# A change to a kernel

A Trainium2 kernel in raw Bass. Each change is traced through the code before it is run; then its result is given, and at the end why.

## The inputs

From the reference program:

~~~python
D_MODEL = 1024
BATCH = 1
SEQ = 512
DEPTH = 2
CTX_LEN = 256
GRID_W = 64
MIX_W = D_MODEL
FOURIER_W = MIX_W // 4
FOURIER_GROUPS = 4
FOURIER_GD = FOURIER_W // FOURIER_GROUPS
POOL_W = MIX_W // 4
POOL_WINDOWS = (2, 4, 8, 16)
POOL_GD = POOL_W // len(POOL_WINDOWS)
ATTN_W = MIX_W - FOURIER_W - POOL_W
QK_DIM = 64
V_DIM = 2 * QK_DIM
N_HEADS = ATTN_W // V_DIM
QK_W = N_HEADS * 2 * QK_DIM
Q_BLOCK = 128
ROPE_THETA = 10000.0
EPS = 1e-6
A_OFF = 0
B_OFF = A_OFF + FOURIER_W
Q_OFF = B_OFF + POOL_W
K_OFF = Q_OFF + QK_W
V_OFF = K_OFF + QK_W
G_OFF = V_OFF + ATTN_W
IN_W = G_OFF + MIX_W
HEAD_DIM = 128
RET_HEADS = D_MODEL // (2 * HEAD_DIM)
RET_DK = HEAD_DIM
RET_DV = HEAD_DIM
HGRN_HEADS = D_MODEL // (2 * HEAD_DIM)
HGRN_DK = HEAD_DIM
HGRN_DV = HEAD_DIM
RET_WIDTH = RET_HEADS * RET_DV
HGRN_WIDTH = HGRN_HEADS * HGRN_DV
MIX_WIDTH = RET_WIDTH + HGRN_WIDTH
RET_QK_W = RET_HEADS * RET_DK
HGRN_QK_W = HGRN_HEADS * HGRN_DK
IN_COLS = sum(SPLIT_SIZES)
D_FF = 2816
def setup_inputs(seed=0):
    out = dict(first_inputs(seed))
    for name, value in second_inputs(seed + 1).items():
        if name != "x":
            out[name + "_2"] = value
    return out
def setup_inputs(seed=0):
    import zlib
    import numpy as np
    out = dict(_drawn_inputs(seed))
    spreads = {}
    factors = {'norm_g': 3.99,
     'qk_norm_g': 8.0,
     'lam_vecs': 4.487,
     'subln_g': 7.383,
     'ret_norm_w_2': 26.189,
     'hgrn_norm_w_2': 27.146,
     'hgrn_lb_logits_2': 8.0,
     'norm1_w_2': 6.784,
     'norm2_w_2': 7.677,
     'ada_b_2': 3.791,
     'conv_b_2': 47.022,
     'final_norm_w_2': 7.33}
    for name, (base, spread) in spreads.items():
        noise = np.random.default_rng([zlib.crc32(name.encode()), seed]).standard_normal(out[name].shape)
        drawn = base * np.exp(spread * noise) if base else spread * noise
        out[name] = jnp.asarray(drawn.astype(out[name].dtype))
    for name, factor in factors.items():
        out[name] = (out[name] * factor).astype(out[name].dtype)
    return out
~~~

## The kernel

This version passes the check below. Parts that the changes do not touch are left out, as marked.

~~~python
import math
from collections import namedtuple
import numpy as np
import concourse.bass as bass
from concourse import mybir
F32 = mybir.dt.float32
F32R = mybir.dt.float32r
BF16 = mybir.dt.bfloat16
I32 = mybir.dt.int32
ALU = mybir.AluOpType
ACT = mybir.ActivationFunctionType
AX = mybir.AxisListType.X
P = 128
D = 1024
KT = D // P
TX = 512
TC = 256
TA = TX + TC
EPS = 1e-6
GRID_W = 64
QK = 64
# ... lines 22 to 24 left out
LEVELS = (1, 2, 4, 8, 16, 32, 64)
SLOT = FFH * P
MOD_COLS = 512
# ... lines 28 to 30 left out
HALVES = (slice(0, QK), slice(QK, P))
# ... lines 32 to 35 left out
RQ, RK, RV, RG, HQ, HF, HI, HG = range(0, 32, 4)
# ... lines 37 to 57 left out
    for which, name in enumerate(("w_pool", "w_fourier")):
# ... lines 59 to 73 left out
    half = np.kron(np.eye(2), np.ones((QK, QK)))
# ... lines 75 to 122 left out
    for half in LEVELS:
# ... lines 124 to 162 left out
class Kernel:
    def __init__(self, nc, dram):
        self.nc, self.dram = nc, dram
        self.sem = Signals(*(nc.alloc_semaphore(name) for name in SIGNALS))
# ... lines 167 to 177 left out
    def place(self, name, shape, dt=F32, at=None):
# ... lines 179 to 200 left out
        self.ps = self.nc.alloc_psum_tensor("ps", [P, 8, 512], F32)
    def place_first(self):
        low = self.lower
# ... lines 204 to 218 left out
        self.proj_r = self.place("proj_rounded", [P, 18, TA], F32R, at=room)
# ... lines 220 to 227 left out
        self.a_q = [self.place(f"a_q{m}", [P, TA], F32R) for m in (0, 1)]
        self.a_khi = [self.place(f"a_khi{m}", [P, TA], F32R) for m in (0, 1)]
# ... lines 230 to 238 left out
        self.conditions = self.place("conditions", [P, 2, D])
        self.f_cw = self.place("f_cw", [P, 2, 2, P])
        self.mod_places = [self.place_mods("in", room + 16 * 3072, 1, self.conditions),
                           self.place_mods("out", low + 40960, 1, self.conditions)]
# ... lines 243 to 288 left out
    def modulation(self, l, first, n=1):
# ... lines 290 to 292 left out
    def column(self, name, k=0, n=1):
        return self.cols[:, self.col[name] + k:self.col[name] + k + n]
    def weight_tile(self, name, l, n, first=0, k=KT):
        return self.dram[name][l].rearrange("(k p) n -> p k n", p=P)[:, first:first + k, n * P:(n + 1) * P]
    def plan_tiles(self):
        self.tiles, self.stage_tiles, s = [], {}, self.sem
# ... lines 299 to 306 left out
        for l in (0, 1):
            bank = 1
            for n in (*range(TILE_Q), *heads, *range(TILE_G, TILE_G + KT)):
                parts = []
                for first, count in LENGTHS[0 if TILE_K <= n < TILE_G else l]:
                    bank = 1 - bank
# ... lines 313 to 317 left out
        for l in (0, 1):
            heads = [tile + r for r in range(HEADS) for tile in (RQ, RK, RV)]
            for i, n in enumerate((*range(HF, HI), *range(HQ, HF), *range(HI, HG), *heads, *range(RG, HQ), *range(HG, 32))):
# ... lines 321 to 323 left out
            for half in (0, 1):
                for i in range(FFH):
                    for j, name in enumerate(("w_gate_2", "w_val_2")):
                        add(("ffn", l, half), i, KT, 1, self.weight_tile(name, l, half * FFH + i), h2, only_x(j), "v")
# ... lines 328 to 332 left out
        for u, t in enumerate(self.tiles):
            done, read, free = [], [], []
            for p, (bank, _, _) in enumerate(t.parts):
                if p + 1 < len(t.parts):
                    halves += 1
                    done.append((s.x_used, halves))
                else:
                    done.append((s.weight_used, u + 1))
                counts[t.evac] += 1
                read.append((s.evacuated_a if t.evac == "a" else s.evacuated_v, counts[t.evac]))
                free.append(occupant.get(bank))
                occupant[bank] = read[-1]
            for table, entry in ((self.part_done, done), (self.part_read, read), (self.bank_free, free)):
                table.append(entry)
            self.evacuated.append(read[-1])
        self.buffers, self.landed, self.load_after, loads = [], [], [], [0, 0, 0]
        second = self.stage_tiles["in2", 0][0]
        for u, t in enumerate(self.tiles):
            v, depth = (u - second, 2) if t.ring else (u, 3)
# ... lines 352 to 355 left out
            self.landed.append((self.weight_landed[slot], loads[slot]))
            self.load_after.append(None if v < depth else (s.weight_split, u - 1) if t.ring else (s.weight_used, u - 2))
    def last_tile(self, stage):
        return self.stage_tiles[stage][-1]
    def plan_chunks(self):
        self.chunks, self.chunks_done = {}, {}
        done, turns, landed, last = 0, {}, [0, 0], {}
        def beside(stage, i, place, source, conditions, outs):
            nonlocal done
            turn = turns[place] = turns.get(place, -1) + 1
            buffer = turn % len(self.mod_places[place][1])
            landed[buffer] += 16
            self.chunks.setdefault((stage, i), []).append(Chunk(place, buffer, (self.mod_landed[buffer], landed[buffer]),
                                                                last.get(buffer, 0), done, source, conditions, outs))
            done += len(outs)
            last[buffer] = self.chunks_done[stage] = done
        def first(stage, i, l, n, rows):
            place = ("in", "out").index(stage[0])
            beside(stage, i, place, self.dram["w_mod_turned"][l, n * P:(n + 1) * P, :], 2,
                   [(v, self.mod1[:, l, v, n:n + 1], self.column("b_mod", 24 * l + n)) for v in rows])
        n = 0
# ... lines 377 to 404 stand in the diff
    k.vector_steps += 1
    k.nc.vector.wait_ge(k.sem.vector_step, k.vector_steps)
def load_tile(k, u):
    t, sync = k.tiles[u], k.nc.sync
    if k.load_after[u]:
        sync.wait_ge(*k.load_after[u])
    sync.dma_start(k.buffers[u][0].rearrange("p (k n) -> p k n", k=t.k), t.source).then_inc(k.landed[u][0], 16)
def round_tile(k, u):
    raw, hi, _ = k.buffers[u]
    k.nc.scalar.wait_ge(*k.landed[u])
    if u >= 2:
        k.nc.scalar.wait_ge(k.sem.weight_used, u - 1)
    k.nc.scalar.activation(hi, raw, ACT.Copy).then_inc(k.sem.weight_rounded, 1)
# ... lines 418 to 421 left out
def multiply_rows(k, u, p, rows, ready=None, after=None):
    t, tensor = k.tiles[u], k.nc.tensor
    _, hi, lo = k.buffers[u]
    bank, first, count = t.parts[p]
# ... lines 426 to 429 left out
    for q in rows:
        if ready:
            ready(q)
        cut = slice(q * P, (q + 1) * P)
        for n, (w, x) in enumerate(((hi, t.pair[0]), (hi, t.pair[1]), (lo, t.pair[0]))):
            last = tensor.matmul(k.ps[:, bank, 0:count], w[:, cut], x[q][:, first:first + count],
                                 start=(q == 0 and n == 0), stop=(q == t.k - 1 and n == 2))
        if q == t.k - 1:
            last.then_inc(k.part_done[u][p][0], 1)
        if after:
            after(q)
# ... lines 441 to 455 stand in the diff
        split_tile(k, u)
def linear_tensor(k, stage, ready=None):
    for i, u in enumerate(k.stage_tiles[stage]):
        multiply_tile(k, u, ready if i == 0 else None)
def linear_scalar(k, stage, then, evacuate=None, conditions=None):
    own = k.stage_tiles[stage]
# ... lines 462 to 482 stand in the diff
    vector.wait_ge(*c.landed)
    for n, (v, out, bias) in enumerate(c.outs):
        if c.done + n:
            vector.wait_ge(k.sem.mod_done, c.done + n)
        vector.tensor_tensor_reduce(out=products[:, :], in0=w[c.buffer][:, :], in1=conditions[:, v, :], scale=1.0,
# ... lines 488 to 493 stand in the diff
    for v in rows:
        row = k.mod_places[place][0][:, v, :]
        k.nc.scalar.activation(row, row, ACT.Silu).then_inc(k.sem.condition_ready, 1)
# ... lines 497 to 504 left out
def norm_tensor(k, call, t):
# ... lines 506 to 508 left out
        last = tensor.matmul(k.ps[:, 6, q:q + 1], k.ssq[:, q * P:(q + 1) * P], k.ones[:, 0:1], start=True, stop=True)
    last.then_inc(s.norm_summed, 1)
    tensor.wait_ge(s.norm_inverted, call + 1)
    for q in range(t // P):
        over = k.roots[:, q:q + 1].broadcast_to([P, P])
        last = tensor.matmul(k.banks(4, t)[:, q * P:(q + 1) * P], over, k.ident, start=True, stop=True)
# ... lines 515 to 527 left out
def norm_root(k, call, t):
    scalar = k.nc.scalar
    scalar.wait_ge(k.sem.norm_summed, call + 1)
    scalar.activation(k.roots[:, 0:t // P], k.ps[:, 6, 0:t // P], ACT.Sqrt, bias=k.eps[:, 0:1],
                      scale=1.0 / D).then_inc(k.sem.norm_rooted, 1)
# ... lines 533 to 551 left out
        for first, count, gain, shift in segments:
# ... lines 553 to 578 left out
        for first, count, gain, shift in segments:
# ... lines 580 to 621 left out
def place_of(k, i, cut=slice(0, TA)):
    return k.proj[:, i, cut]
def key_place(k, h, cut=slice(0, TA)):
    return k.proj[:, 4 + 3 * h, cut]
def query_place(k, h, cut=slice(0, TA)):
# ... lines 627 to 649 left out
def fourier_tensor(k, l, s):
# ... lines 651 to 658 left out
    if s in (6, 9):
        g = (6, 9).index(s)
        tensor.wait_ge(*k.evacuated[k.stage_tiles["in", l][g]])
# ... lines 662 to 700 left out
    n, tensor, (first, length, g) = k.sem, k.nc.tensor, pool_parts(l)[m]
# ... lines 702 to 705 left out
def rope_tensor(k, l, h, r):
    n, tensor, at, own = k.sem, k.nc.tensor, HEADS * l + h, k.stage_tiles["in", l]
    if r in (0, 5):
# ... lines 709 to 714 left out
        for c in range((TA, SPAN[l])[j] // P):
# ... lines 716 to 744 left out
def keys_of(j):
    return (0, TA) if j < TX // P else (TX, TC)
def score_view(k, count):
    return k.banks(2, 2 * TA).rearrange("p (m n) -> p m n", m=2)[:, :, 0:count]
def score_tensor(k, l, h, j):
    n, tensor, at = k.sem, k.nc.tensor, unit(l, h, j)
    first, count = keys_of(j)
    cut = slice(j * P, (j + 1) * P)
# ... lines 753 to 755 left out
        tensor.wait_ge(n.a_prepared_v, 4 * head)
        tensor.wait_ge(n.a_prepared_g, 2 * head)
    if h == j == 0:
# ... lines 759 to 775 stand in the diff
    for h, j in scored_at(l, s - 5):
        at, (first, count) = unit(l, h, j), keys_of(j)
        tensor.wait_ge(n.p_moved, at + 1)
        if j == 0:
            tensor.wait_ge(n.v_copied, 2 * (HEADS * l + h) + 2)
        chunks = range(first // P, (first + count) // P)
        for c in chunks:
            last = tensor.matmul(k.ps[:, 6, 2 * P:3 * P], value_blocks(k, h)[:, c, :], k.a_pt[:, c, :],
                                 start=(c == chunks[0]), stop=(c == chunks[-1]))
        last.then_inc(n.headed, 1)
    for h, j in scored_at(l, s - 4):
        at, (first, count) = unit(l, h, j), keys_of(j)
# ... lines 788 to 798 left out
def norm_heads_tensor(k, l, s):
    for heads, _, summed, _, spread in HEAD_GROUPS:
# ... lines 801 to 816 left out
        last = tensor.matmul(k.ps[:, 7, at:at + 1], k.head_sq[h % 2][:, c * P:(c + 1) * P], k.ones[:, 0:1], start=True,
                             stop=True)
    last.then_inc(n.head_summed, 1)
def spread_first_head(k, l, h, p, bank):
    n, tensor, (first, count) = k.sem, k.nc.tensor, LENGTHS[l][p]
# ... lines 822 to 824 left out
    for c in range(count // P):
        at = 6 * (h % 2) + first // P + c
        last = tensor.matmul(k.ps[:, bank, c * P:(c + 1) * P], k.head_roots[:, at:at + 1].broadcast_to([P, P]), k.ident,
                             start=True, stop=True)
    last.then_inc(n.head_spread, 1)
def first_scalar(k, l):
    own = k.stage_tiles["in", l]
    for s in range(STEPS):
        i = s // 4
        if s % 4 == 2 and len(k.tiles[own[i]].parts) == 2:
            first_evacuate(k, l, i, 0)
        if s % 4 == 0:
# ... lines 837 to 844 stand in the diff
            pool_scalar(k, l, s - 23)
        h, r = head_at(s, 21, 12)
        if h is not None:
# ... lines 848 to 855 left out
def first_evacuate(k, l, i, p):
    n, scalar, u = k.sem, k.nc.scalar, k.stage_tiles["in", l][i]
    t = k.tiles[u]
    bank, first, count = t.parts[p]
    product, cut = k.ps[:, bank, 0:count], slice(first, first + count)
# ... lines 861 to 863 left out
    elif i >= 16:
        if p == 0:
            if GATE_AT[i - 16] < 16:
                scalar.wait_ge(n.headed, unit(l, (GATE_AT[i - 16] - 4) // 3, QUERIES[l] - 1) + 1)
            elif i == 22:
                scalar.wait_ge(n.mod_done, k.chunks_done["in", l])
        scalar.activation(place_of(k, GATE_AT[i - 16], cut), product, ACT.Tanh, scale=0.5).then_inc(n.gate_curved, 1)
    else:
# ... lines 872 to 875 left out
        else:
# ... lines 877 to 882 left out
            scalar.activation(place_of(k, i, cut), product, ACT.Copy,
                              scale=k.column("qk_norm_g", 2 * l + 1 - kind)).then_inc(n.evacuated_a, 1)
def fourier_scalar(k, l, s):
# ... lines 886 to 903 left out
    if l == 0 and s in (18, 19):
# ... lines 905 to 907 left out
        scalar.activation(k.f_bx[:, g, :, 0:TC], k.ps[:, 5 + g, :].rearrange("p (c n) -> p c n", c=2), ACT.Copy).then_inc(
            n.f_moved, 1)
    if l == 0 and s in (21, 22):
        g = s - 21
        scalar.wait_ge(n.f_product, 2 + g + 1)
        scalar.activation(place_of(k, g, C_), k.ps[:, 3 + g, 0:TC], ACT.Copy).then_inc(n.f_stored, 1)
def pool_scalar(k, l, m):
    if m >= 2 * parts_of(l):
        return
    n, scalar, (first, length, g) = k.sem, k.nc.scalar, pool_parts(l)[m]
    scalar.wait_ge(n.pool_product, 4 * l + m + 1)
    scalar.activation(place_of(k, 2 + g, slice(first, first + length)), k.ps[:, (2, 5, 6, 3)[m], 0:length], ACT.Copy,
                      scale=k.column("pool_scale", 2 * l + g)).then_inc(n.pool_stored, 1)
# ... lines 921 to 924 left out
        count = 2 * (TA, SPAN[l])[j] // P
# ... lines 926 to 938 left out
def prepare_scalar(k, l, h, r):
    n, scalar, at = k.sem, k.nc.scalar, HEADS * l + h
    if r == 0:
        scalar.wait_ge(n.k_scaled, 2 * at + 2)
        if h:
            scalar.wait_ge(n.scored, unit(l, h, 0))
        else:
            scalar.wait_ge(n.f_stored, 4 * l + 2 * parts_of(l))
        for m in (0, 1):
            scalar.activation(k.a_khi[m][HALVES[1 - m], :], key_place(k, h)[HALVES[m], :], ACT.Copy).then_inc(
                n.a_prepared_a, 1)
    if r == 1:
        scalar.wait_ge(n.qk_roped, 2 * at + 2)
        for m in (0, 1):
            scalar.activation(k.a_q[m][HALVES[m], 0:SPAN[l]], query_place(k, h)[HALVES[m], 0:SPAN[l]], ACT.Copy).then_inc(
                n.a_prepared_a, 1)
def attention_scalar(k, l, s):
    n, scalar = k.sem, k.nc.scalar
    for h, j in scored_at(l, s - 5):
        at = unit(l, h, j)
        scalar.wait_ge(n.headed, at + 1)
        scalar.activation(query_place(k, h, slice(j * P, (j + 1) * P)), k.ps[:, 6, 2 * P:3 * P], ACT.Copy).then_inc(
            n.head_stored, 1)
    for h, j in scored_at(l, s - 4):
        at, (first, count) = unit(l, h, j), keys_of(j)
# ... lines 964 to 969 left out
        at, (first, count) = unit(l, h, j), keys_of(j)
# ... lines 971 to 978 left out
def norm_heads_scalar(k, l, s):
    for g, (heads, squared, _, rooted, _) in enumerate(HEAD_GROUPS):
# ... lines 981 to 985 left out
def square_first_head(k, l, h):
# ... lines 987 to 993 left out
    scalar.activation(k.head_sq[h % 2][:, 0:SPAN[l]], query_place(k, h, slice(0, SPAN[l])), ACT.Square).then_inc(
# ... lines 995 to 1002 left out
def round_row(k, l, row):
    n, scalar, t = k.sem, k.nc.scalar, SPAN[l]
    scalar.wait_ge(n.row_gated, KT * l + row + 1)
    scalar.activation(k.proj_r[:, GATE_AT[row], 0:t], k.proj[:, VALUE_AT[row], 0:t], ACT.Copy).then_inc(n.row_high, 1)
def first_vector(k, l):
    own = k.stage_tiles["in", l]
    k.nc.vector.wait_ge(k.sem.rope_landed, 16)
    for s in range(STEPS):
# ... lines 1011 to 1023 left out
        if h is not None:
            prepare_vector(k, l, h, r)
        for h, j in scored_at(l, s):
            maxima_vector(k, l, h, j)
# ... lines 1028 to 1038 stand in the diff
    bank, first, count = k.tiles[u].parts[p]
    vector.wait_ge(n.gate_curved, KT * parts_of(0) * l + parts_of(l) * (i - 16) + p + 1)
    place = place_of(k, GATE_AT[i - 16], slice(first, first + count))
    vector.scalar_tensor_tensor(place, place, 1.0, k.ps[:, bank, 0:count], ALU.add, ALU.mult).then_inc(n.evacuated_v, 1)
def pool_vector(k, l, m):
# ... lines 1044 to 1046 left out
    first, length, g = pool_parts(l)[m]
    cut, edge = slice(first, first + length), 16
    low, high, whole = slice(0, 64), slice(64, P), slice(0, P)
    vector.wait_ge(*k.evacuated[k.stage_tiles["in", l][2 + g]])
# ... lines 1051 to 1057 left out
    sums = [(1, 0, -1, 0, 7, whole), (2, 1, -1, 1, 6, high if g == 0 else whole)]
    if g == 1:
        sums += [(1, 2, -2, 2, 4, whole), (2, 1, -4, 4, 0, high)]
# ... lines 1061 to 1064 left out
    for rows, src in ((low, 1), (high, 2)):
# ... lines 1066 to 1071 left out
        last = vector.tensor_tensor(mean[rows, g, cut], mean[rows, g, cut], pad[rows, 0, edge:edge + length], ALU.subtract)
# ... lines 1073 to 1081 left out
        count = 2 * SPAN[l] // P
# ... lines 1083 to 1090 left out
        place, sines = (key_place, query_place)[j](k, h, X_), k.ssq[:, X_]
# ... lines 1092 to 1099 left out
        first, count = LENGTHS[0][j]
        place = key_place(k, h, slice(first, first + count))
# ... lines 1102 to 1104 left out
def prepare_vector(k, l, h, r):
    n, vector, at, t = k.sem, k.nc.vector, HEADS * l + h, SPAN[l]
    if r == 0:
        vector.wait_ge(n.k_scaled, 2 * at + 2)
        if h:
            vector.wait_ge(n.scored, unit(l, h, 0))
        else:
            vector.wait_ge(n.f_stored, 4 * l + 2 * parts_of(l))
        for m in (0, 1):
            own = HALVES[m]
            vector.tensor_copy(k.a_khi[m][own, :], key_place(k, h)[own, :]).then_inc(n.a_prepared_v, 1)
# ... lines 1116 to 1122 left out
def maxima_vector(k, l, h, j):
    n, vector, at = k.sem, k.nc.vector, unit(l, h, j)
    st = k.a_st[:, at % 2, :]
    vector.wait_ge(n.scored, at + 1)
# ... lines 1127 to 1132 left out
    count = keys_of(j)[1]
# ... lines 1134 to 1141 left out
    for g, (heads, _, summed, rooted, spread) in enumerate(HEAD_GROUPS):
# ... lines 1143 to 1155 left out
        last = vector.scalar_tensor_tensor(k.head_roots[:, at:at + blocks], k.ps[:, 7, at:at + blocks], 1.0 / P,
                                           k.head_eps[:, at:at + blocks], ALU.mult, ALU.add)
# ... lines 1158 to 1162 left out
def scale_first_head(k, l, h, p, bank):
    n, vector, (first, count) = k.sem, k.nc.vector, LENGTHS[l][p]
    vector.wait_ge(n.head_spread, spread_place(l, h, p) + 1)
    value = query_place(k, h, slice(first, first + count))
    vector.scalar_tensor_tensor(value, value, k.small[:, 8 + l:9 + l], k.ps[:, bank, 0:count], ALU.mult, ALU.mult).then_inc(
        n.head_scaled, 1)
def gate_row(k, l, row):
    n, vector, t, u = k.sem, k.nc.vector, SPAN[l], k.stage_tiles["in", l][16 + row]
# ... lines 1171 to 1178 left out
def first_gpsimd(k, l):
    own = k.stage_tiles["in", l]
# ... lines 1181 to 1188 left out
def prepare_gpsimd(k, l, h, splits, rows):
# ... lines 1190 to 1194 left out
    for m in (0, 1):
        own = HALVES[m]
        gpsimd.wait_ge(n.a_prepared_v, 4 * at + m + 1)
        gpsimd.tensor_tensor(k.proj_r[own, 4 + 3 * h, :], key_place(k, h)[own, :], k.a_khi[m][own, :].bitcast(F32),
                             ALU.subtract).then_inc(n.a_prepared_g, 1)
        gpsimd.wait_ge(n.a_prepared_g, 2 * at + m + 1)
def rest_of_row(k, l, row):
    n, gpsimd, t = k.sem, k.nc.gpsimd, SPAN[l]
    gpsimd.wait_ge(n.row_high, KT * l + row + 1)
    gpsimd.tensor_tensor(k.proj_r[:, VALUE_AT[row], 0:t], k.proj[:, VALUE_AT[row], 0:t],
                         k.proj_r[:, GATE_AT[row], 0:t].bitcast(F32), ALU.subtract).then_inc(n.row_low, 1)
def first_out_tensor(k, l):
    n, own = k.sem, k.stage_tiles["out", l]
# ... lines 1208 to 1223 left out
def first_out_scalar(k, l):
    own = k.stage_tiles["out", l]
    square_first_head(k, l, 3)
# ... lines 1227 to 1234 stand in the diff
    for p in range(parts_of(l)):
        scale_first_head(k, l, 3, p, 2 + p)
    gate_row(k, l, KT - 1)
    settle_vector(k, k.nc.vector.memset(k.ssq[:, 0:SPAN[l]], 0.0))
    linear_vector(k, ("out", l), first_residual(k, l))
def first_out_gpsimd(k, l):
    own = k.stage_tiles["out", l]
# ... lines 1242 to 1245 left out
def start_sync(k):
    s, sync, dram = k.sem, k.nc.sync, k.dram
    sync.dma_start(k.cols[:, :], dram["columns"]).then_inc(s.columns_landed, 16)
    sync.dma_start(k.lamv[:, :, :, :].rearrange("p l a k -> p (l a k)"),
                   dram["lam_vecs"].rearrange("l a k -> (l a k)").rearrange("(o n) -> o n", o=1).broadcast_to(
                       [P, 512])).then_inc(s.lam_landed, 16)
    for half in (0, 1):
        rows = slice(half * KT // 2, (half + 1) * KT // 2)
        sync.dma_start(k.xT[:, rows, :], dram["tokens"][:, rows, :]).then_inc((s.x_landed0, s.x_landed1)[half], 16)
    sync.dma_start(k.squares[:, :, :], dram["squares"]).then_inc(s.consts_landed, 16)
    for j in range(MOD_SLOTS):
# ... lines 1257 to 1262 stand in the diff
    sync.dma_start(k.wblk[:, :, :, :, :], dram["group_weights"]).then_inc(s.group_weights_landed, 16)
    sync.wait_ge(s.first_mod_product, len(MOD_ORDER))
def load_first_chunk(k, j):
    c = MOD_ORDER[j]
    source = k.dram["w_mod_first"].rearrange("(k p) n -> p k n", p=P)[:, :, c * MOD_COLS:(c + 1) * MOD_COLS]
    k.nc.sync.dma_start(k.mod_chunks[j % MOD_SLOTS][:, :, :], source).then_inc(k.first_mod_landed[j], 16)
# ... lines 1269 to 1295 left out
def first_mod_vector(k, half):
    s, vector = k.sem, k.nc.vector
    vector.wait_ge(s.first_mod_turned, 2 * half + 2)
    for v in (0, 1):
        for which in (0, 1):
            at = 8 * which + 4 * half
            bank = 16 * half + 8 * which + v
            last = vector.tensor_tensor(k.mod1[:, 0, v, at:at + 4], k.ps[:, half, bank:bank + 8:2],
                                        k.column("b_mod", at, 4), ALU.add)
# ... lines 1305 to 1307 left out
def start_scalar(k):
    s, scalar = k.sem, k.nc.scalar
    scalar.wait_ge(s.columns_landed, 16)
    scalar.activation(k.act_c[:, :], k.column("c", 0, 16), ACT.Silu).then_inc(s.conditions_ready, 1)
# ... lines 1312 to 1315 left out
def start_vector(k):
# ... lines 1317 to 1327 left out
    for l in range(2):
        vector.tensor_scalar(sub_gain[:, l:l + 1], k.column("subln_g", l), 1.0 - init[l], None, ALU.mult)
    for q in range(KT):
        vector.wait_ge((s.x_landed0, s.x_landed1)[q // 4], 16)
        add_squares(k, k.xT[:, q, :], slice(0, TA), k.square[:, :], q == KT - 1)
    vector.wait_ge(s.lam_exp, 1)
    for l in range(2):
        last = vector.scalar_tensor_tensor(lam[:, l:l + 1], dots[:, 2 * l + 1:2 * l + 2], -init[l],
                                           dots[:, 2 * l:2 * l + 1], ALU.add, ALU.subtract)
    last.then_inc(s.lam_ready, 1)
def first_norm_segments(k, l):
    return [(0, TX, k.norm_gain[:, l, 0, :], k.mod1[:, l, 0, 0:8]),
            (TX, TC, k.norm_gain[:, l, 1, :], k.mod1[:, l, 1, 0:8])]
def first_norm_gain(k, l, first, n):
    s, vector = k.sem, k.nc.vector
    for v in range(2):
        vector.scalar_tensor_tensor(k.norm_gain[:, l, v, first:first + n], k.mod1[:, l, v, 8 + first:8 + first + n], 1.0,
                                    k.column("norm_g", 8 * l + first, n), ALU.add, ALU.mult).then_inc(s.norm_gain_ready, 1)
# ... lines 1346 to 1370 stand in the diff
        for v, (bank, first, count) in enumerate(t.parts):
            x = k.xT[:, t.n, first:first + count]
            vector.wait_ge(*k.part_done[u][v])
            vector.scalar_tensor_tensor(x, k.ps[:, bank, 0:count], k.mod1[:, l, v, 16 + t.n:17 + t.n], x, ALU.mult,
# ... lines 1375 to 1378 left out
def bounds_vector(k):
    s, vector = k.sem, k.nc.vector
    lg, e = k.column("hgrn_lb_logits_2", 0, 8), k.small[:, 16:24]
# ... lines 1382 to 1384 left out
        last = vector.tensor_tensor(e[:, 4 * l:4 * l + 4], lg[:, 4 * l:4 * l + 4], mx, ALU.subtract)
# ... lines 1386 to 1390 left out
        last = vector.tensor_tensor(e[:, 4 * l:4 * l + 4], e[:, 4 * l:4 * l + 4], tot, ALU.mult)
# ... lines 1392 to 1395 left out
def bounds_scalar(k):
    scalar = k.nc.scalar
    scalar.wait_ge(k.sem.bound_max, 1)
# ... lines 1399 to 1405 stand in the diff
    if j == 0:
        vector.wait_ge(s.bounds_ready, 1)
        settle_vector(k, vector.tensor_scalar(k.keep, k.bounds[:, l, :], -1.0, 1.0, ALU.mult, ALU.add))
# ... lines 1409 to 1411 left out
def second_start_sync(k):
    s, sync = k.sem, k.nc.sync
    sync.wait_ge(s.weight_used, k.last_tile(("out", 1)) + 1)
    sync.wait_ge(s.mod_done, k.chunks_done["out", 1])
    sync.dma_start(k.rope2[:, :, :], k.dram["rope_half"]).then_inc(s.second_tables_landed, 16)
    sync.dma_start(k.decay[:, :, :], k.dram["decay"]).then_inc(s.second_tables_landed, 16)
    sync.dma_start(k.masks[:, :], k.dram["level_masks"]).then_inc(s.second_tables_landed, 16)
def second_residual(k, l, gate, squares):
    def evacuate(u):
        t, vector = k.tiles[u], k.nc.vector
        x = k.xT[:, t.n, X_]
        vector.wait_ge(k.sem.weight_used, u + 1)
# ... lines 1424 to 1435 left out
def mixer_tensor(k, l, ready):
    own = k.stage_tiles["in2", l]
    for i, u in enumerate(own):
        multiply_tile(k, u, ready if i == 0 else None, lambda q: q == 3 and mixer_tensor_middle(k, l, i))
        mixer_tensor_end(k, l, i)
def mixer_tensor_middle(k, l, i):
    s, tensor, own, at = k.sem, k.nc.tensor, k.stage_tiles["in2", l], HEADS * l
    if i == 8:
        tensor.wait_ge(s.g_key, at + HEADS)
        tensor.wait_ge(*k.evacuated[own[7]])
        for c in range(16):
            cut = slice(c * P, (c + 1) * P)
# ... lines 1448 to 1489 left out
def mixer_tensor_end(k, l, i):
    s, tensor, at = k.sem, k.nc.tensor, HEADS * l
    if 9 <= i < 16:
        j = i - 9
        half, bank = LEVELS[j], level_bank(j)
# ... lines 1495 to 1552 left out
def sum_head(k, l, n):
    s, tensor, done = k.sem, k.nc.tensor, 8 * l
    tensor.wait_ge(s.m_squared, done + n + 1)
# ... lines 1556 to 1558 left out
        last = tensor.matmul(k.ps[:, 2, 4 * n + q:4 * n + q + 1], square_place(k, n)[:, q * P:(q + 1) * P], k.ones[:, 0:1],
                             start=True, stop=True)
    last.then_inc(s.m_summed, 1)
def spread_head(k, l, n):
    s, tensor, done = k.sem, k.nc.tensor, 8 * l
    tensor.wait_ge(s.m_inverted, 2 * l + n // 4 + 1)
    if n >= 3:
        tensor.wait_ge(s.m_scaled, done + n - 2)
    for q in range(TX // P):
        last = tensor.matmul(k.ps[:, 3 + n % 3, q * P:(q + 1) * P], k.roots[:, 4 * n + q:4 * n + q + 1].broadcast_to([P, P]),
# ... lines 1569 to 1572 left out
def head_gain(k, l, n):
    return k.column("hgrn_norm_w_2", HEADS * l + n) if n < HEADS else k.column("ret_norm_w_2", HEADS * l + n - HEADS)
# ... lines 1575 to 1577 left out
    return (n + HEADS) % (2 * HEADS)
def mixer_scalar(k, l):
    own = k.stage_tiles["in2", l]
    for i, u in enumerate(own):
# ... lines 1582 to 1589 stand in the diff
    s, scalar, u = k.sem, k.nc.scalar, k.stage_tiles["in2", l][i]
    t, at = k.tiles[u], HEADS * l
    product, h = k.ps[:, t.parts[0][0], :], t.n % 4
    scalar.wait_ge(s.weight_used, u + 1)
    if HF <= t.n < HI:
        cut = slice(h * TX, (h + 1) * TX)
        scalar.activation(k.f[:, cut], product, ACT.Sigmoid)
        last = scalar.activation(k.key[:, cut], product, ACT.Sigmoid, scale=-1.0)
    elif HQ <= t.n < HF:
        last = scalar.activation(k.g_q[:, h * TX:(h + 1) * TX], product, ACT.Silu)
    elif HI <= t.n < HG:
        last = scalar.activation(k.g_v[:, h, :, :].rearrange("p c n -> p (c n)"), product, ACT.Copy)
    elif t.n < RK:
        last = scalar.activation(k.r_out[:, h, :], product, ACT.Copy)
    elif t.n < RV:
        if h >= 2:
            scalar.wait_ge(s.r_rotated, 2 * (at + h - 1))
        last = scalar.activation(k.raw_k[h % 2][:, :], product, ACT.Copy)
    elif t.n < RG:
        if h >= 2:
# ... lines 1610 to 1617 stand in the diff
    s, scalar, at = k.sem, k.nc.scalar, HEADS * l
    if 9 <= i < 13:
        h = i - 9
        scalar.wait_ge(s.g_v_turned, at + h + 1)
# ... lines 1622 to 1649 left out
    if i in (23, 27):
        group = (23, 27).index(i)
        scalar.wait_ge(s.m_summed, 8 * l + 4 * group + 4)
        cut = slice(16 * group, 16 * group + 16)
# ... lines 1654 to 1675 left out
def mixer_vector(k, l):
    s, vector, own, at = k.sem, k.nc.vector, k.stage_tiles["in2", l], HEADS * l
    vector.wait_ge(s.second_tables_landed, 48)
    settle_vector(k, vector.memset(k.g_diag[:, :], 0.0))
    for i in range(len(own)):
        if 1 <= i < 5:
            decay_keys(k, l, i - 1)
        if i == 8:
# ... lines 1684 to 1686 left out
            vector.copy_predicated(k.g_diag[:, :].rearrange("p (c n) -> p c n", n=P),
                                   k.masks[:, 0:P].rearrange("p (o n) -> p o n", o=1).broadcast_to([P, 16, P]),
# ... lines 1689 to 1712 left out
            gate_head(k, l, 1)
            rest_of_head(k, l, 4)
            rest_of_head(k, l, 5)
        if i == 31:
# ... lines 1717 to 1724 stand in the diff
def decay_keys(k, l, h):
    vector, cut = k.nc.vector, slice(h * TX, (h + 1) * TX)
    vector.wait_ge(*k.evacuated[k.stage_tiles["in2", l][h]])
    vector.scalar_tensor_tensor(k.f[:, cut], k.key[:, cut], k.bounds[:, l, h:h + 1], k.f[:, cut], ALU.mult, ALU.add)
    vector.tensor_scalar(k.key[:, cut], k.key[:, cut], k.keep[:, h:h + 1], None, ALU.mult).then_inc(k.sem.g_key, 1)
def grow_level(k, l, j):
    s, vector, half = k.sem, k.nc.vector, LEVELS[j]
    f, keys, queries = (x[:, :].rearrange("p (b t) -> p b t", t=2 * half) for x in (k.f, k.key, k.g_q))
# ... lines 1733 to 1735 left out
    vector.tensor_tensor(queries[:, :, half:], queries[:, :, half:], f[:, :, half - 1:half].broadcast_to(shape), ALU.mult)
    settle_vector(k, vector.tensor_tensor(keys[:, :, 0:half], keys[:, :, 0:half],
                                          f[:, :, 2 * half - 1:].broadcast_to(shape), ALU.mult))
    vector.tensor_tensor(f[:, :, 2 * half - 1:], f[:, :, 2 * half - 1:], f[:, :, half - 1:half], ALU.mult).then_inc(
        s.g_grown, 1)
def take_level(k, l, j):
    s, vector, half = k.sem, k.nc.vector, LEVELS[j]
    shape = [P, 16, QK // half, half]
    vector.wait_ge(s.g_taken, 8 * l + j + 1)
    vector.copy_predicated(
        k.g_diag[:, :].rearrange("p (c b t) -> p c b t", c=16, t=2 * half)[:, :, :, half:],
        k.masks[:, P + QK * j:P + QK * j + QK].rearrange("p (o b t) -> p o b t", o=1, t=half).broadcast_to(shape),
        k.banks(level_bank(j), 1024).rearrange("p (c b t) -> p c b t", c=16, t=half)).then_inc(s.g_taken, 1)
def grow_far(k, l):
    s, vector = k.sem, k.nc.vector
    f, keys, queries = (x[:, :].rearrange("p (b t) -> p b t", t=2 * P) for x in (k.f, k.key, k.g_q))
# ... lines 1752 to 1754 left out
    vector.tensor_tensor(queries[:, :, P:], queries[:, :, P:], f[:, :, P - 1:P].broadcast_to(shape), ALU.mult)
    vector.tensor_tensor(keys[:, :, 0:P], keys[:, :, 0:P], f[:, :, 2 * P - 1:].broadcast_to(shape), ALU.mult).then_inc(
        s.g_far_grown, 1)
def rotate(k, l, r, j):
    s, vector, own = k.sem, k.nc.vector, k.stage_tiles["in2", l]
# ... lines 1760 to 1762 left out
    before = 2 * (HEADS * l + r) + j
    if before:
        vector.wait_ge(s.r_rotated, before)
    for half, other in (HALVES, HALVES[::-1]):
        last = vector.tensor_tensor(k.r_t[half, :], raw[other, :], k.rope2[other, 1, :], ALU.mult)
# ... lines 1768 to 1787 left out
def gate_head(k, l, n):
    s, vector, value, own = k.sem, k.nc.vector, head_value(k, n), k.stage_tiles["in2", l]
# ... lines 1790 to 1798 left out
def ffn_scalar(k, l, half):
    s, scalar = k.sem, k.nc.scalar
    def evacuate(u):
        i = k.tiles[u].n
        if u % 2 == 0:
            scalar.wait_ge(s.weight_used, u + 1)
            if i:
                scalar.wait_ge(*k.evacuated[u - 1])
            scalar.activation(k.conv[:, :], k.ps[:, 0, :], ACT.Identity, bias=k.column("conv_b_2", 22 * l + half * FFH + i),
                              scale=k.column("conv_w_2", 66 * l + 44 + half * FFH + i)).then_inc(s.conv_linear, 1)
        else:
            scalar.wait_ge(*k.evacuated[u - 1])
            scalar.activation(k.conv[:, :], k.conv[:, :], ACT.Silu).then_inc(s.conv_silu, 1)
    return evacuate
def ffn_vector(k, l, half):
    s, vector = k.sem, k.nc.vector
    def evacuate(u):
# ... lines 1816 to 1824 left out
        else:
            vector.wait_ge(s.conv_silu, n)
            vector.wait_ge(s.weight_used, u + 1)
# ... lines 1828 to 1839 left out
def final_sync(k):
    s, sync = k.sem, k.nc.sync
    for q in range(0, KT, 2):
        sync.wait_ge(s.final_scaled, q + 2)
        sync.dma_start(k.dram["out"][:, q:q + 2, :], k.final_y[:, q:q + 2, :]).then_inc(s.out_stored, 16)
# ... lines 1845 to 1847 left out
def tensor_program(k):
# ... lines 1849 to 1855 left out
    for l in range(2):
# ... lines 1857 to 1860 left out
        for half in (0, 1):
            linear_tensor(k, ("ffn", l, half), norm_ready(k, 3 + 2 * l) if half == 0 else None)
# ... lines 1863 to 1865 left out
def vector_program(k):
    vector = k.nc.vector
    start_vector(k)
    for l in range(2):
        t = SPAN[l]
        if l:
            vector.wait_ge(k.sem.mod_done, k.chunks_done["in", 0])
            first_norm_gain(k, 1, 0, KT)
            vector.wait_ge(k.sem.norm_gain_ready, 6)
        norm_vector(k, l, TA, first_norm_segments(k, l), k.norm_tmp, k.norm_h, (k.h_hi, k.h_lo),
# ... lines 1876 to 1879 left out
    for l in range(2):
# ... lines 1881 to 1887 left out
        for half in (0, 1):
            linear_vector(k, ("ffn", l, half), ffn_vector(k, l, half))
# ... lines 1890 to 1894 left out
def scalar_program(k):
    start_scalar(k)
    def gains(half):
        if half:
            first_mod_scalar(k, 1)
            round_tile(k, 0)
        k.nc.scalar.wait_ge(k.sem.norm_gain_ready, 2 * half + 2)
    for l in range(2):
# ... lines 1903 to 1905 left out
        norm_scalar(k, l, TA, first_norm_segments(k, l), k.norm_tmp, (k.h_hi, k.h_lo), None if l else gains)
        if l == 0:
            silu_conditions(k, 0, 0, (0, 1))
# ... lines 1909 to 1911 left out
    for l in range(2):
        round_tile(k, first_tile(k, ("in2", l)))
        k.nc.scalar.wait_ge(k.sem.layer_vectors_ready, 2 * l + 1)
        norm_scalar(k, 2 + 2 * l, TX, second_norm_segments(k, l, 0), k.norm_tmp2, k.h2)
        k.heads_before = 8 * l
        mixer_scalar(k, l)
        linear_scalar(k, ("out2", l), True)
# ... lines 1919 to 1925 stand in the diff
    for l in range(2):
        norm_gpsimd(k, l, TA, k.norm_h, (k.h_hi, k.h_lo), None if l else lambda: split_tile(k, 0))
        first_gpsimd(k, l)
        first_out_gpsimd(k, l)
    for l in range(2):
# ... lines 1931 to 1935 left out
        for half in (0, 1):
            linear_gpsimd(k, ("ffn", l, half), True)
            linear_gpsimd(k, ("down", l, half), half == 0)
def sync_program(k):
    sync = k.nc.sync
# ... lines 1941 to 1953 stand in the diff
    import concourse.bacc as bacc
    from concourse.bass_utils import run_bass_kernel_spmd as run
    nc = bacc.Bacc("TRN2", target_bir_lowering=False, num_devices=1)
    arrays = lay_out(inputs)
    dram = {k: nc.dram_tensor(f"in_{k}", v.shape, mybir.dt.from_np(v.dtype), kind="ExternalInput").ap()
            for k, v in arrays.items()}
    dram["out"] = nc.dram_tensor("out", (P, KT, TX), F32, kind="ExternalOutput").ap()
    k = Kernel(nc, dram)
# ... lines 1962 to 1967 left out
    return np.ascontiguousarray(r.results[0]["out"].transpose(2, 1, 0).reshape(1, TX, D))
~~~

## The check

Each version is built for the chip and then run in the instruction-level simulator with its race detector on. The run must end, and the outputs must be finite and agree with the reference within bounds. A version can fail by a data race, a semaphore race, a deadlock, NaN or inf, wrong values, a read of memory that it has not written, or a refusal by the build. The simulator fills memory that was never written with NaN and refuses most reads of bytes that still belong to an earlier tile.

## Change 1, to the kernel above

~~~diff
--- before.py
+++ after.py
@@ -377,28 +377,27 @@
         def second(stage, i):
             nonlocal n
             place = ("in", "out", "in2", "ffn").index(stage[0])
-            beside(stage, i, place, self.dram["ada_w_turned"][n // 48, n % 48 * P:(n % 48 + 1) * P, :], (3, 3, 4, 5)[place],
+            beside(stage, i, place, self.dram["ada_w_turned"][n // 48, n % 48 * P:(n % 48 + 1) * P, :],
+                   3 if place < 2 else 2 + place + 2 * stage[1],
                    [((1, 1, 0, 0)[place], self.mod2[:, n:n + 1], self.column("ada_b_2", n))])
             n += 1
         early = [(0, 16 + c) for c in range(8)] + [(1, c) for c in range(16)]
         for i, (l, c) in enumerate(early):
-            first(*((("in", 0), i + 1) if i < 20 else (("out", 0), i - 20)), l, c, (0, 1))
+            first(*((("in", 0), i + 1) if i < 20 else (("out", 0), i - 19)), l, c, (0, 1))
         for i in range(1, 21):
             if i <= 8:
                 first(("in", 1), i, 1, 15 + i, (0,))
             else:
                 second(("in", 1), i)
-            if i % 2:
-                second(("in", 1), i)
-        for i in range(7):
+        for i in range(1, 8):
             second(("out", 1), i)
-        for i in range(24):
-            second(("in2", 0), max(i, 2))
-        for half in (0, 1):
-            for i in range(3, 22):
-                second(("ffn", 0, half), i)
-                if i >= 19 + half:
-                    second(("ffn", 0, half), i)
+        for l in (0, 1):
+            for i in range(24):
+                second(("in2", l), max(i, 3))
+            for half in (0, 1):
+                for i in sorted([*range(4, 22, 2), *((5, 9, 13) if l == 0 and half else ())]):
+                    if n < (96 if l else 64):
+                        second(("ffn", l, half), i)
         assert n == 96, n
 def settle_vector(k, instruction):
     instruction.then_inc(k.sem.vector_step, 1)
@@ -441,15 +440,9 @@
 def multiply_tile(k, u, ready=None, after=None):
     for p in range(len(k.tiles[u].parts)):
         multiply_rows(k, u, p, range(k.tiles[u].k), ready, after)
-def linear_sync(k, stage, conditions=None):
-    own = k.stage_tiles[stage]
-    for i, u in enumerate(own):
+def linear_sync(k, stage):
+    for u in k.stage_tiles[stage]:
         load_tile(k, u)
-        if conditions and i == 1:
-            k.nc.sync.wait_ge(k.sem.weight_used, own[0] + 1)
-            load_condition(k, conditions, 0, 2)
-        for c in k.chunks.get((stage, i), ()):
-            load_chunk(k, c)
 def linear_gpsimd(k, stage, then):
     own = k.stage_tiles[stage]
     for u in own[1:] + ([own[-1] + 1] if then else []):
@@ -462,21 +455,27 @@
     for i, u in enumerate(own):
         if u != own[-1] or then:
             round_tile(k, u + 1)
-        if conditions and i == 2:
-            silu_conditions(k, *conditions)
+        if conditions and i == 3:
+            silu_conditions(k, *conditions, (0,))
         if evacuate:
             evacuate(u)
+        if conditions and i == 1:
+            k.nc.scalar.wait_ge(k.sem.weight_used, own[0] + 1)
+            scalar_load_condition(k, conditions[0], 0, 2)
+        load_chunks(k, stage, i + 1)
 def linear_vector(k, stage, evacuate=None):
     for i, u in enumerate(k.stage_tiles[stage]):
         if evacuate:
             evacuate(u)
-        for c in k.chunks.get((stage, i), ()):
-            sum_chunk(k, c)
-def load_chunk(k, c):
-    sync = k.nc.sync
-    if c.free:
-        sync.wait_ge(k.sem.mod_done, c.free)
-    sync.dma_start(k.mod_places[c.place][1][c.buffer][:, :], c.source).then_inc(c.landed[0], 16)
+        sum_chunks(k, stage, i)
+def load_chunks(k, stage, i):
+    for c in k.chunks.get((stage, i), ()):
+        if c.free:
+            k.nc.scalar.wait_ge(k.sem.mod_done, c.free)
+        k.nc.scalar.dma_start(k.mod_places[c.place][1][c.buffer][:, :], c.source).then_inc(c.landed[0], 16)
+def sum_chunks(k, stage, i):
+    for c in k.chunks.get((stage, i), ()):
+        sum_chunk(k, c)
 def sum_chunk(k, c):
     vector, (conditions, w, products) = k.nc.vector, k.mod_places[c.place]
     vector.wait_ge(k.sem.condition_ready, c.conditions)
@@ -488,6 +487,11 @@
                                     scalar=bias, op0=ALU.mult, op1=ALU.add, accum_out=out).then_inc(k.sem.mod_done, 1)
 def load_condition(k, place, v, which):
     k.nc.sync.dma_start(k.mod_places[place][0][:, v, :], k.dram["conditions"][which:which + 1, :].broadcast_to(
+        [P, D])).then_inc(k.sem.condition_landed, 16)
+def scalar_load_condition(k, place, v, which, done=0):
+    if done:
+        k.nc.scalar.wait_ge(k.sem.mod_done, done)
+    k.nc.scalar.dma_start(k.mod_places[place][0][:, v, :], k.dram["conditions"][which:which + 1, :].broadcast_to(
         [P, D])).then_inc(k.sem.condition_landed, 16)
 def silu_conditions(k, place, earlier, rows):
     k.nc.scalar.wait_ge(k.sem.condition_landed, 16 * (earlier + len(rows)))
@@ -759,17 +763,28 @@
         tensor.wait_ge(n.pool_stored, 4 * l + 2 * parts_of(l))
     else:
         tensor.wait_ge(n.exped, 2 * at)
-    for m, bank, column, b, w in SCORE_PIECES[j >= TX // P]:
-        out, keys = k.ps[:, bank, column:column + w], slice(first + b, first + b + w)
-        tensor.matmul(out, k.a_q[m][:, cut], k.a_khi[m][:, keys], start=True, stop=False)
-        if (m, bank, w) == (1, 3, TC) and count == TA:
-            tensor.wait_ge(n.scored_third, k.score_thirds)
-        last = tensor.matmul(out, k.a_q[m][HALVES[m], cut], k.proj_r[HALVES[m], 4 + 3 * h, keys], start=False, stop=True)
-        if (m, bank) == (0, 3):
-            last.then_inc(n.scored_third, 1)
+    *pieces, last = SCORE_PIECES[j >= TX // P]
+    def view(piece):
+        _, bank, column, b, w = piece
+        return k.ps[:, bank, column:column + w], slice(first + b, first + b + w)
+    def high(piece, start):
+        out, keys = view(piece)
+        return tensor.matmul(out, k.a_q[piece[0]][:, cut], k.a_khi[piece[0]][:, keys], start=start, stop=not start)
+    def low(piece, start):
+        out, keys = view(piece)
+        own = HALVES[piece[0]]
+        return tensor.matmul(out, k.a_q[piece[0]][own, cut], k.proj_r[own, 4 + 3 * h, keys], start=start, stop=not start)
+    for piece in pieces:
+        high(piece, True)
+    for i, piece in enumerate(reversed(pieces)):
+        done = low(piece, False)
+        if i == 0:
+            done.then_inc(n.scored_third, 1)
             k.score_thirds += 1
-    last.then_inc(n.scored, 1)
-SCORE_PIECES = (((0, 3, 0, TX, TC), (0, 2, 0, 0, TX), (1, 4, 0, TC, TX), (1, 3, TC, 0, TC)),
+    tensor.wait_ge(n.scored_third, k.score_thirds)
+    low(last, True)
+    high(last, False).then_inc(n.scored, 1)
+SCORE_PIECES = (((0, 2, 0, 0, TX), (1, 4, 0, TC, TX), (0, 3, 0, TX, TC), (1, 3, TC, 0, TC)),
                 ((0, 2, 0, 0, TC), (1, 3, TC, 0, TC)))
 def attention_tensor(k, l, s):
     n, tensor = k.sem, k.nc.tensor
@@ -837,8 +852,12 @@
             if s:
                 first_evacuate(k, l, i - 1, len(k.tiles[own[i - 1]].parts) - 1)
             round_tile(k, own[i] + 1)
-        if l and s == 5:
+        if l and s == 6:
+            scalar_load_condition(k, 0, 1, 2, k.chunks_done["out", 0])
+        if l and s == 14:
             silu_conditions(k, 0, 2, (1,))
+        if s % 4 == 1:
+            load_chunks(k, ("in", l), i)
         attention_scalar(k, l, s)
         fourier_scalar(k, l, s)
         if 23 <= s < 27:
@@ -1028,11 +1047,8 @@
         norm_heads_vector(k, l, s)
         if s in (69, 73, 77, 81, 85, 89, 93):
             gate_row(k, l, (s - 69) // 4)
-        chunks = k.chunks.get((("in", l), i), ())
-        if s % 4 == 1 and len(chunks) == 2:
-            sum_chunk(k, chunks[0])
-        if s % 4 == 3 and chunks:
-            sum_chunk(k, chunks[-1])
+        if s % 4 == 3:
+            sum_chunks(k, ("in", l), i)
     gate_vector(k, l, 23, len(k.tiles[own[23]].parts) - 1)
 def gate_vector(k, l, i, p):
     n, vector, u = k.sem, k.nc.vector, k.stage_tiles["in", l][i]
@@ -1227,8 +1243,10 @@
     round_tile(k, own[1])
     root_first_heads(k, l, 2)
     round_row(k, l, KT - 1)
-    for u in own[1:] if l == 0 else own[1:-1]:
-        round_tile(k, u + 1)
+    for i, u in enumerate(own):
+        load_chunks(k, ("out", l), i)
+        if i and (l == 0 or i < KT - 1):
+            round_tile(k, u + 1)
 def first_out_vector(k, l):
     vary_first_heads(k, l, 2, (3,))
     invert_first_heads(k, l, 2)
@@ -1257,6 +1275,8 @@
         load_first_chunk(k, j)
     sync.wait_ge(s.first_mod_product, 1)
     load_first_chunk(k, MOD_SLOTS)
+    for u in (0, 1):
+        load_tile(k, u)
     for v in (0, 1):
         load_condition(k, 0, v, v)
     sync.dma_start(k.rope[:, :, :], dram["rope_axial"]).then_inc(s.rope_landed, 16)
@@ -1346,25 +1366,13 @@
 def first_sync(k, l):
     s, sync, own = k.sem, k.nc.sync, k.stage_tiles["in", l]
     for i, u in enumerate(own):
-        load_tile(k, u)
-        if i == 1:
+        if l or i > 1:
+            load_tile(k, u)
+        if i == 2:
             sync.wait_ge(s.weight_used, own[0] + 1)
             sync.dma_start(k.dft_x[:, :, :, :], k.dram["dft_x"]).then_inc(s.tables_landed, 16)
             sync.dma_start(k.dft_ctx[:, :, :, :], k.dram["dft_ctx"]).then_inc(s.tables_landed, 16)
             sync.dma_start(k.inv_count[:, :, :], k.dram["inv_count"]).then_inc(s.tables_landed, 16)
-            if l:
-                sync.wait_ge(s.mod_done, k.chunks_done["out", 0])
-                load_condition(k, 0, 1, 2)
-        for c in k.chunks.get((("in", l), i - 1), ()):
-            load_chunk(k, c)
-def first_out_sync(k, l):
-    own = k.stage_tiles["out", l]
-    for i, u in enumerate(own):
-        load_tile(k, u)
-        if i == 1:
-            k.nc.sync.wait_ge(k.sem.weight_used, own[0])
-        for c in k.chunks.get((("out", l), i - 1), ()):
-            load_chunk(k, c)
 def first_residual(k, l):
     def evacuate(u):
         t, vector, whole = k.tiles[u], k.nc.vector, slice(0, SPAN[l])
@@ -1399,7 +1407,7 @@
     scalar.activation(k.small[:, 16:24], k.small[:, 16:24], ACT.Exp).then_inc(k.sem.bound_exp, 1)
 def layer_vectors(k, l, j):
     s, vector = k.sem, k.nc.vector
-    vector.wait_ge(s.mod_done, k.chunks_done[((("out", 1), ("in2", 0)), (("ffn", 0, 1), ("ffn", 0, 1)))[l][j]])
+    vector.wait_ge(s.mod_done, k.chunks_done[((("out", 1), ("in2", 0)), (("ffn", 0, 1), ("in2", 1)))[l][j]])
     vector.scalar_tensor_tensor(k.gains2[:, 8 * j:8 * j + 8], k.modulation(l, (SC1, SC2)[j], 8), 1.0,
                                 k.column(("norm1_w_2", "norm2_w_2")[j], 8 * l, 8), ALU.add, ALU.mult).then_inc(
         s.layer_vectors_ready, 1)
@@ -1582,8 +1590,11 @@
         round_tile(k, u + 1)
         mixer_scalar_products(k, l, i)
         mixer_evacuate(k, l, i)
-        if l == 0 and i == 1:
-            silu_conditions(k, 2, 3, (0,))
+        if i == 0:
+            scalar_load_condition(k, 2, 0, 2)
+        if i == 2:
+            silu_conditions(k, 2, 3 + 2 * l, (0,))
+        load_chunks(k, ("in2", l), i + 1)
     for n in (1, 2, 3):
         round_head(k, l, n)
 def mixer_evacuate(k, l, i):
@@ -1610,8 +1621,8 @@
             scalar.wait_ge(s.r_v_turned, at + h - 1)
         last = scalar.activation(k.raw_v[h % 2][:, :], product, ACT.Copy)
     else:
-        if l == 0 and t.n == RG:
-            scalar.wait_ge(s.mod_done, k.chunks_done["in2", 0])
+        if t.n == RG:
+            scalar.wait_ge(s.mod_done, k.chunks_done["in2", l])
         last = scalar.activation((k.gate_r if t.n < HQ else k.gate_h)[:, h, :], product, ACT.Silu)
     last.then_inc(s.evacuated_a, 1)
 def mixer_scalar_products(k, l, i):
@@ -1717,8 +1728,7 @@
             gate_head(k, l, 2)
             for n in (6, 7, 0):
                 rest_of_head(k, l, n)
-        for c in k.chunks.get((("in2", l), i), ()):
-            sum_chunk(k, c)
+        sum_chunks(k, ("in2", l), i)
     gate_head(k, l, 3)
     for n in (1, 2, 3):
         rest_of_head(k, l, n)
@@ -1919,7 +1929,7 @@
         k.nc.scalar.wait_ge(k.sem.layer_vectors_ready, 2 * l + 2)
         norm_scalar(k, 3 + 2 * l, TX, second_norm_segments(k, l, 1), k.norm_tmp2, k.h2)
         for half in (0, 1):
-            linear_scalar(k, ("ffn", l, half), True, ffn_scalar(k, l, half), (3, 4, (0,)) if l == half == 0 else None)
+            linear_scalar(k, ("ffn", l, half), True, ffn_scalar(k, l, half), None if half else (3, 4 + 2 * l))
             linear_scalar(k, ("down", l, half), half == 0)
     norm_root(k, 6, TX)
 def gpsimd_program(k):
@@ -1941,13 +1951,13 @@
     start_sync(k)
     for l in range(2):
         first_sync(k, l)
-        first_out_sync(k, l)
+        linear_sync(k, ("out", l))
     second_start_sync(k)
     for l in range(2):
-        linear_sync(k, ("in2", l), 2 if l == 0 else None)
+        linear_sync(k, ("in2", l))
         linear_sync(k, ("out2", l))
         for half in (0, 1):
-            linear_sync(k, ("ffn", l, half), 3 if l == half == 0 else None)
+            linear_sync(k, ("ffn", l, half))
             linear_sync(k, ("down", l, half))
     final_sync(k)
 def kernel(**inputs):
~~~

### Trace

1. The hunks, in order:
 - `plan_chunks`: new positions and condition numbers, and layer-1 chunks in `("in2",1)` and `("ffn",1,0)`.
 - `linear_sync`, `linear_scalar`, `load_chunks`: chunk and condition DMAs move from the sync queue to the scalar queue.
 - `score_tensor`: order of pieces in banks 2, 3, 4, and `scored_third`.
 - `first_scalar`: condition reload at s=6, silu at 14, loads at s%4==1.
 - `first_vector`: one sum at s%4==3.
 - `first_out_scalar`: loads in the tile loop.
 - `start_sync`: tiles 0 and 1 loaded earlier.
 - `first_sync`: tables at i==2, `first_out_sync` removed.
 - `layer_vectors`, `mixer_scalar`, the RG wait, `mixer_vector`, and the `scalar_program` and `sync_program` calls.

2. Does `assert n == 96` hold? `("in",1)` has i=9..20, which is 12. `("out",1)` adds 7, giving 19. `("in2",0)` adds 24, giving 43. ffn half 0 adds 9 (4,6,...,20), giving 52, and half 1 adds 9+3, giving 64. Layer 1: `in2` gives 88, ffn half 0 adds eight to 96, and the rest is refused by `n < 96`. It holds.

3. Is each column ready before use? Layer 0 needs 16 columns for its first gain, and `chunks_done["out",1]` covers 19. Its second needs 40, and 43 are done. Layer 1 needs 48..63, and `chunks_done["ffn",0,1]` covers 64. Its second gain needs up to 87, and the table now names `("in2",1)`, which covers 88. Columns 88..95 are summed in `("ffn",1,0)` at positions 4..18, before `down`. In the first half, gates 16..23 of layer 1 come at `("in",1)` positions 1..8, before `out`. For c=12..15 of layer 1, the wait in `vector_program` names only `("in",0)`. The last of them now lies at `("out",0)` position 4. Vector evacuations of tiles 5 to 7 follow, and tensor waits on that of tile 5 before it signals vector for tile 7, so the sum is long complete. No column is late.

4. Condition counts. Start loads two rows and silu waits 32, so ready is 2. Layer 1 loads one: 16*(2+1)=48, ready 3. `in2` 0: (2,3) waits 64, ready 4. ffn 0: (3,4) waits 80, ready 5. `in2` 1: 3+2=5 waits 96, ready 6. ffn 1: 4+2=6 waits 112, ready 7. The plan asks 3, then 2+2+0=4, 2+3+0=5, 6, 7. They agree. Each later load is issued by scalar after its previous condition wait, so no other increment can meet a wait.

5. Can the reload of row 1 in place 0 overwrite a row still read? It waits `chunks_done["out", 0]`, the last reader of the ctx row. Chunks `("in",1)` 1..8 use only v=0, and row 1 is first needed at position 9 (s=39), after silu at s=14.

6. Can scalar block on a sum that itself needs later scalar work? Take the stricter case of one buffer.
 - `in`: scalar at s=4i+1 waits for the sum at vector s=4i-1, which is behind it. First trip i=1, s=5; last i=20, s=81 waits for s=79.
 - `out`: `load_chunks(i)` waits for sum i-1 after `evacuate`, and tile i was already rounded in trip i-1. Position 7 is summed in the eighth trip.
 - `in2`: at scalar i=2, position 3 holds four chunks because of `max(i, 3)`. The second or third load waits for a sum in vector trip 3. That trip runs `decay_keys(k, l, 2)`, waiting on tile 2's evacuation, which `mixer_evacuate` issued before the loads, and `silu_conditions` also precedes them. Middle trip 8: scalar loads position 9 after tile 9 is rounded and tile 8 evacuated, so vector trip 8 can finish on the printed lines. Last: position 23 loads at i=22, and RG at i=24 waits for its sum.
 - ffn: position 5 loads at i=4, needing sum 4, whose vector evacuation needs `conv_linear` of tile 4, already issued. No cycle is found; some vector lines are left out.

7. Are the target regions free? The `in2` condition is loaded after `mixer_evacuate` i=0, which waits `weight_used` own[0]+1, the same threshold as the removed sync wait. In layer 1 that also follows the whole previous layer through the norm. The silu gates that follow chunks now wait in both layers: `if t.n == RG`. In ffn the load again waits own[0]+1. In `out`, the removed wait was `weight_used >= own[0]`; `round_tile(own[1])` waits u-1=own[0] before any load. In `in`, s=5 follows `round_tile(own[1]+1)`, which waits own[0]+1. The buffer's own reuse is guarded by `c.free`, and `landed` follows the execution order of the stages.

8. Scores, j<4. Highs start in bank 2, bank 4, bank 3 columns 0..255. Lows then run in reverse: bank 3 first with the `scored_third` increment, then 4, then 2. After the wait, `low(last, True)` starts columns 256..511 of bank 3. Does that start destroy the first group? The Trainium skill, PSUM page, says `first_mm` clears bits and not data, and the bank-3 group is already closed by its low. The last high adds with start False. Banks 2 and 4 hold one open group each.

9. Row tiles: the low of m=0 uses rows 0..63, that of m=1 rows 64..127, both into bank 3. The same page says different row tiles may not write one bank at once. `wait_ge(n.scored_third, k.score_thirds)` separates them. The final high uses all 128 rows right after a 64-row low, the mirror of the former order; the Trainium skill does not name that case as a collision. For j>=4, pieces has one entry, bank 2, and last is bank 3. The increment now fires there also, and `k.score_thirds` rises with it. Columns still match `score_view`: m=1 occupies flat columns 768..1535.

10. `first_sync`: for l=0 tiles 0 and 1 are skipped since `start_sync` issues them; their `load_after` is None. Tile 2 also needs no wait (depth 3). Tables at i==2 wait for tile 0's products, and tile 0 and 1 data are already issued, so no cycle. Tables in layer 1 come one load later; their readers wait on `tables_landed`.

11. Do tile buffers 0 and 1 overlap `mod_chunks`? Formerly their loads followed `wait_ge(s.first_mod_product, len(MOD_ORDER))`; now only product 1 precedes them. The addresses of both are in left-out lines. The printed lines show no overlap, nor rule one out, so this remains the open risk, a race if they share bytes.

12. Forecast: counts, conditions, region waits and the score order close. The riskiest new accesses are the early `load_tile` writes, followed by bank 3's second group, which the `scored_third` wait closes. The former rest on unprinted placement. A pass is expected, with a data race as the alternative.

Verdict before the run: it passes the check (chance of passing: 73 in 100).

### Result

The version passed the check. It also gave the right result on a Trainium2 chip.

## Why change 1 passed

A near version deadlocked:

~~~text
DeadlockException: Deadlock detected!
simulate(): machine quiescent with 17 timeline(s) still parked — deadlock:
  core 0 I-1172: parked on SemWait { wait: SyncWait { sync_type: semaphore, id: 119, ant_name: Some("weight_rounded"), wait_mode: sem_ge_imm, wait_value: Some(141), wait_reg: None }, receive_overhead_ns: 35 }
  core 0 I-13926: parked on SemWait { wait: SyncWait { sync_type: semaphore, id: 127, ant_name: Some("mod_done"), wait_mode: sem_ge_imm, wait_value: Some(116), wait_reg: None }, receive_overhead_ns: 4 }
[cut]
~~~

From that version to this one:

~~~diff
--- before.py
+++ after.py
@@ -396,11 +396,7 @@
                 second(("in2", l), max(i, 3))
             for half in (0, 1):
-                for i in range(4, 22, 2):
+                for i in sorted([*range(4, 22, 2), *((5, 9, 13) if l == 0 and half else ())]):
                     if n < (96 if l else 64):
                         second(("ffn", l, half), i)
-                if l == 0 and half:
-                    for i in range(5, 13, 2):
-                        if n < 64:
-                            second(("ffn", l, half), i)
         assert n == 96, n
 def settle_vector(k, instruction):
~~~

The easiest place to break was the numbering in `plan_chunks`. `beside` fixes each chunk's buffer, `landed`, `done` and `free` in call order, while the scalar and vector queues take chunks by tile position. The two orders must agree, and `sorted([*range(4, 22, 2), *((5, 9, 13) if l == 0 and half else ())])` makes them agree in `("ffn", 0, 1)`.

The near version registered positions 4 to 20 first, then 5, 7 and 9. Counted from the code, 108 sums precede that stage. Position 4 brings `mod_done` to 109, position 18 to 116 and position 20 to 117. With two buffers, which fits the message, position 5 reuses the buffer of position 18, so its load waits for 116. Scalar issues that load in trip 4, before it rounds tile 6, so position 18 can never be summed.

The message agrees: I-13926 waits for `mod_done` 116, and I-1172 waits for `weight_rounded` 141. Likely these are that scalar load and a consumer of the next rounded tile; the message names no engines. The rule comes from the code: a load's `c.free` must name a sum that can finish before it. In the passing order, position 5's `free` lies at or before position 4's sum.

The trace in hindsight. The forecast was right. Step 6 decided the deadlock question: its one-buffer test gives "position 5 loads at i=4, needing sum 4", which holds because the list is sorted. Step 2 used that list only for the total 96, and no step said that registration order must match position order, so this risk was closed without naming its guard. 

Step 11 rested on left-out addresses, and step 6 partly on left-out vector lines. Step 3's "long complete" for c=12..15 was argued without quoted waits. The check settles the doubt about early `load_tile` writes against `mod_chunks` for the simulated schedule. The chip's right result shows no harm there from the 64-row low followed by the full-row high in bank 3.

To carry over. When DMA loads share rotating buffers and their wait counts are assigned in a planning loop, check that the loop registers them in the order in which both queues execute them, not only that their total is right.
